# A change to a kernel

A Trainium2 kernel in raw Bass. Each change is traced through the code before it is run; then its result is given, and at the end why.

## The inputs

From the reference program:

~~~python
D_MODEL = 2048
BATCH = 1
SEQ = 512
DEPTH = 1
CHUNK = 64
HEAD_DIM = 64
SWA_Q_HEADS = D_MODEL // 128
SWA_KV_HEADS = SWA_Q_HEADS // 4
SWA_WINDOW = 128
SWA_WINDOW_CHUNKS = SWA_WINDOW // CHUNK
SB_HEADS = D_MODEL // 128
SB_BLOCK = 128
N_MEM = 256
X_HEADS = 4
X_HEAD_DIM = 128
FFN_HIDDEN = -(-8 * D_MODEL // 768) * 256
ROPE_THETA = 10000.0
NORM_EPS = 1e-6
NEG_INF = -1e30
SWA_Q_W = SWA_Q_HEADS * HEAD_DIM
SWA_KV_W = SWA_KV_HEADS * HEAD_DIM
SB_W = SB_HEADS * HEAD_DIM
IN_SPLITS = (SWA_Q_W, SWA_Q_W + SWA_KV_W, SWA_Q_W + 2 * SWA_KV_W,
             SWA_Q_W + 2 * SWA_KV_W + SB_W, SWA_Q_W + 2 * SWA_KV_W + 2 * SB_W)
IN_WIDTH = SWA_Q_W + 2 * SWA_KV_W + 3 * SB_W
kernel_name = "hybrid_swa_sink_stickbreaking_gated_block"
_drawn_inputs = setup_inputs
def setup_inputs(seed: int = 0) -> dict:
    key = jax.random.key(seed)
    ks = jax.random.split(key, 24)
    f32 = jnp.float32
    def w(k, shape, fan_in):
        return jax.random.normal(k, shape, f32) * (fan_in ** -0.5)
    def gain(k, shape):
        return 1.0 + 0.02 * jax.random.normal(k, shape, f32)
    x = jax.random.normal(ks[0], (BATCH, SEQ, D_MODEL), f32)
    mem = jax.random.normal(ks[1], (BATCH, N_MEM, D_MODEL), f32)
    offset = jax.random.randint(ks[2], (BATCH, 1), 0, 4096, dtype=jnp.int32)
    positions = (jnp.arange(SEQ, dtype=jnp.int32)[None, :] + offset).astype(jnp.int32)
    return {
        "x": x,
        "mem": mem,
        "positions": positions,
        "norm_mix_g": gain(ks[3], (DEPTH, D_MODEL)),
        "w_in": w(ks[4], (DEPTH, D_MODEL, IN_WIDTH), D_MODEL),
        "sinks": 0.5 * jax.random.normal(ks[5], (DEPTH, SWA_Q_HEADS), f32),
        "w_branch_a": w(ks[6], (DEPTH, SWA_Q_W, D_MODEL), SWA_Q_W),
        "w_branch_b": w(ks[7], (DEPTH, SB_W, D_MODEL), SB_W),
        "w_gate": w(ks[8], (DEPTH, D_MODEL, 2 * D_MODEL), D_MODEL),
        "b_gate": 0.02 * jax.random.normal(ks[9], (DEPTH, 2 * D_MODEL), f32),
        "w_out": w(ks[10], (DEPTH, D_MODEL, D_MODEL), D_MODEL),
        "norm_cross_g": gain(ks[11], (DEPTH, D_MODEL)),
        "norm_mem_g": gain(ks[12], (DEPTH, D_MODEL)),
        "w_xq": w(ks[13], (DEPTH, D_MODEL, X_HEADS * X_HEAD_DIM), D_MODEL),
        "w_xkv": w(ks[14], (DEPTH, D_MODEL, 2 * X_HEADS * X_HEAD_DIM), D_MODEL),
        "w_xo": w(ks[15], (DEPTH, X_HEADS * X_HEAD_DIM, D_MODEL), X_HEADS * X_HEAD_DIM),
        "norm_ffn_g": gain(ks[16], (DEPTH, D_MODEL)),
        "w_gu": w(ks[17], (DEPTH, D_MODEL, 2 * FFN_HIDDEN), D_MODEL),
        "w_down": w(ks[18], (DEPTH, FFN_HIDDEN, D_MODEL), FFN_HIDDEN),
        "final_norm_g": gain(ks[19], (D_MODEL,)),
    }
def setup_inputs(seed=0):
    import zlib
    import numpy as np
    out = dict(_drawn_inputs(seed))
    spreads = {}
    factors = {'norm_mix_g': 6.066,
     'sinks': 8.0,
     'b_gate': 8.0,
     'norm_cross_g': 8.0,
     'norm_mem_g': 8.0,
     'norm_ffn_g': 4.146,
     'final_norm_g': 2.915}
    for name, (base, spread) in spreads.items():
        noise = np.random.default_rng([zlib.crc32(name.encode()), seed]).standard_normal(out[name].shape)
        drawn = base * np.exp(spread * noise) if base else spread * noise
        out[name] = __import__('jax').numpy.asarray(drawn.astype(out[name].dtype))
    for name, factor in factors.items():
        out[name] = (out[name] * factor).astype(out[name].dtype)
    return out
~~~

## The kernel

This version passes the check below. Parts that the changes do not touch are left out, as marked.

~~~python
import numpy as np
from contextlib import ExitStack, contextmanager
import concourse.bass as bass
from concourse import mybir
P = 128
D = 2048
S = 512
KT = D // P
HD = 64
HALF = HD // 2
SWA_HEADS, SWA_KV = D // 128, D // 128 // 4
SWA_W, KV_W = SWA_HEADS * HD, SWA_KV * HD
# ... lines 13 to 38 left out
MIXES = (FFN // P - DIRECT) // 2
MIX_UNITS = 8
U_MIX = U_FFN + 4 * DIRECT
U_DOWN = U_MIX + MIX_UNITS * MIXES
# ... lines 43 to 69 left out
ROPED_FOR = tuple(max(ROPED.index(f"q{2 * d + 1}"), ROPED.index(f"k{2 * d // 4}")) + 1 for d in range(DUOS))
# ... lines 71 to 84 left out
READ_STEPS = 3
FREED_BY = {1: 1, 3: 2, 5: 3}
TOLD = (0, 2, 4)
INLINE = 10, 11
ORDER = [*INLINE, *(p for p in range(1, MIXES + 1) if p not in INLINE), 0]
UPS_STORED = [1 + sum(q not in INLINE for q in range(1, p + 1)) for p in range(MIXES + 1)]
# ... lines 91 to 93 left out
    def at(self, k=0):
# ... lines 95 to 111 left out
def block_kernel(nc, w, xT, xN, memT, params, rope_const, pos, out):
# ... lines 113 to 115 left out
    with ctx:
        def sb(name, shape, dt, stack=ctx):
            return stack.enter_context(nc.sbuf_tensor(name, shape, dt))
        def sem(name):
            return ctx.enter_context(nc.semaphore(name))
# ... lines 121 to 127 left out
        rstd = sb("rstd", [P, S], F32)
# ... lines 129 to 159 left out
        with ExitStack() as a:
            sb("place_of_t_hi", [P, KT, S], F32, a)
            cg = sb("cg", [P, 2, S], F32, a)
            cu = sb("cu", [P, 2, S], F32, a)
# ... lines 164 to 171 left out
            va = sb("va", [P, QT + SHIFTED, KV_W], F32, a)
            qa = sb("qa", [P, 8 * P], F32, a)
            pr = [sb(f"pr{n}", [P, 8, P], F32, a) for n in range(2)]
            stat_a = sb("stat_a", [P, 2, 6, 8], F32, a)
        mem_stat = sb("mem_stat", [P, NM], F32)
        qx = sb("qx", [P, XH, S], F32)
        with ExitStack() as a:
            mem = sb("mem", [P, KT, NM], F32, a)
        with ExitStack() as a:
            kx = sb("kx", [P, XH, NM], F32, a)
            vx = sb("vx", [P, 2, XH * XD], F32, a)
            s_x = sb("s_x", [P, 4, NM], F32, a)
            pt_x = sb("pt_x", [P, 2, S], F32, a)
        gt, sg = cg[:, 0, :], cu[:, 0, :]
        va_t = tuple(pr[0][:, 4 * n:4 * n + 4, :].rearrange("p a b -> p (a b)") for n in range(2))
        pos_t = qa[:, 0:S]
        gate_b, gate_a = (scaled, vt), (pos_t, rb)
        diag = sq_sum
        square_tmp = (gt, sg)
        acc = [ctx.enter_context(nc.psum_tensor(f"acc{n}", [P, S], F32)) for n in range(2)]
        both_ps = ctx.enter_context(nc.psum_tensor("ps", [P, 6 * S], F32))
        ps = [both_ps[:, 3 * S * n:3 * S * (n + 1)] for n in range(2)]
        raw_in = [sem(f"raw_in{n}") for n in range(RING)]
        hi_done, lo_done = sem("hi_done"), sem("lo_done")
        unit_done = sem("unit_done")
        half_done = sem("half_done")
        acc_free = sem("acc_free")
        par_in, pos_in, mem_in = sem("par_in"), sem("pos_in"), sem("mem_in")
        x_in = [sem(f"x_in{n}") for n in range(KT // X_TILES)]
        const_ready = sem("const_ready")
        x_tokens_in = [sem(f"x_tokens_in{t}") for t in range(QT)]
        token_squared, diag_ready, rstd_in = sem("token_squared"), sem("diag_ready"), sem("rstd_in")
        h_hi, h_lo = sem("h_hi"), sem("h_lo")
        mg_hi, mg_lo = sem("mg_hi"), sem("mg_lo")
        mem_hi, mem_lo = sem("mem_hi"), sem("mem_lo")
        cross_squared, cross_summed = sem("cross_squared"), sem("cross_summed")
        squared, squares_added = sem("squared"), sem("squares_added")
        sq_ready, sq_done = sem("sq_ready"), sem("sq_done")
        stat_done, std_ready, rstd_ready = sem("stat_done"), sem("std_ready"), sem("rstd_ready")
        z_done, a_turned, pv_done = sem("z_done"), sem("a_turned"), sem("pv_done")
        zb_ready, p_ready, sums_ready = sem("zb_ready"), sem("p_ready"), sem("sums_ready")
        soft_ready = sem("soft_ready")
        u_ready, a_ready, a_hi_done, a_lo_done = (sem(n) for n in ("u_ready", "a_ready", "a_hi_done", "a_lo_done"))
        o_hi_done = sem("o_hi_done")
        ps_free = sem("ps_free")
        qk_hi_done, qk_lo_done = sem("qk_hi_done"), sem("qk_lo_done")
        tr_done, v_hi_done, va_ready = sem("tr_done"), sem("v_hi_done"), sem("va_ready")
        sig_ready, mix_ready = sem("sig_ready"), sem("mix_ready")
        ang_ready, trig_ready = sem("ang_ready"), sem("trig_ready")
        rot_ready, qa_ready = sem("rot_ready"), sem("qa_ready")
        s_done, max_ready, exp_ready, prob_ready = (sem(n) for n in ("s_done", "max_ready", "exp_ready", "prob_ready"))
        ptr_done, pt_ready = sem("ptr_done"), sem("pt_ready")
        hid_hi, hid_lo = sem("hid_hi"), sem("hid_lo")
# ... lines 225 to 230 stand in the diff
        x_back = [sem(f"x_back{n}") for n in range(KT // X_TILES)]
        x_gained, t_made, t_hi_done, t_lo_done = (sem(n) for n in ("x_gained", "t_made", "t_hi_done", "t_lo_done"))
        sums_made = sem("sums_made")
        gated, hid_made, products_read = sem("gated"), sem("hid_made"), sem("products_read")
        products_done = sem("products_done")
        gate_t = nc.dram_tensor("gate_t", (FFN // P // 2, P, 2, S), F32).ap()
        up_t = nc.dram_tensor("up_t", (FFN // P // 2, P, 2, S), F32).ap()
        x_spill = nc.dram_tensor("x_spill", (P, KT, S), F32).ap()
        piece_done, gained = sem("piece_done"), sem("gained")
        out_ready, stored = sem("out_ready"), sem("stored")
        act_step, dve_step = sem("act_step"), sem("dve_step")
        def act_tile(k):
            return act_hi[:, k, :], act_lo[:, k, :]
        def hc_tile(k):
            return act_tile(k) if k < UK else (act2_hi[:, k - UK, :], act2_lo[:, k - UK, :])
        def o_tile(k):
            return o_hi[:, k, :], o_lo[:, k, :]
        def act2_tile(k):
            return act2_hi[:, k, :], act2_lo[:, k, :]
        mem_hi_v = act_hi[:, UK:KT, :].rearrange("p a (b n) -> p (a b) n", n=NM)
        mem_lo_v = act_lo[:, UK:KT, :].rearrange("p a (b n) -> p (a b) n", n=NM)
        def mem_tile(k):
            return mem_hi_v[:, k, :], mem_lo_v[:, k, :]
        def late_bank(i):
            n = i - FIRST_DONE
            return ps[0][:, S * n:S * (n + 1)] if n < 3 else ps[1][:, S * (n - 2):S * (n - 1)] if n < 5 else acc[n % 2] \
                if n < 7 else ps[0][:, 0:S]
        def f(ap):
            return ap.bitcast(F32)
        def blocks(ap):
# ... lines 261 to 266 stand in the diff
            return raw[:, 2 * (n % 4):2 * (n % 4) + 2, :].rearrange("p r (b c) -> p (r b) c", b=4)
        def mix_half(hi, n):
            if n % 3 == 0:
                return (wm_hi if hi else wm_lo)[:]
            ring = (w_hi if hi else w_lo)[:].rearrange("p r (b c) -> p (r b) c", b=4)
            return ring[:, 7 * (n % 3 - 1):7 * (n % 3), :]
        def hid_part(slot, b):
            return slice(UK + GROUP * slot + b, UK + GROUP * slot + b + 2)
        def sig_tmp(b):
            return (cg, cu)[b // 2][:]
        def bank(n, i):
            if i == 0:
                return acc[n][:]
            return both_ps[:, S * (i - 1):S * i]
        def two_banks(t, h):
            return both_ps[:, 2 * S * t:2 * S * (t + 1)].rearrange("p (a s) -> p a s", a=2)[:, :, SH * h:SH * (h + 1)]
        def swa_rows(d, hf, n):
            rows, bank = slice(HD * n, HD * n + HD), slice(S * n, S * (n + 1))
            return (rows, slice(2 * d, 2 * d + 2), slice(2 * P * hf, 2 * P * (hf + 1))), (rows, bank)
        block = ctx.enter_context(nc.Block())
        @block.sync
        def _(sp):
            def weights(n):
                if n >= RING:
                    sp.wait_ge(lo_done, n - RING + 1)
                sp.dma_start(raw[:, n % RING, :], w[n, :, :]).then_inc(raw_in[n % RING], 16)
            def features(c):
                part = slice(X_TILES * c, X_TILES * (c + 1))
                sp.dma_start(x[:, part, :], xT[:, part, :]).then_inc(x_in[c], 16)
            def tokens(t):
                sp.dma_start(x_tokens[:, t, :], xN[:, t, :]).then_inc(x_tokens_in[t], 16)
            weights(0)
            features(0)
            weights(1)
            weights(2)
            for c in range(1, 4):
                features(c)
            tokens(0)
            tokens(1)
            weights(3)
            features(4)
            features(5)
            tokens(2)
            features(6)
            features(7)
            weights(4)
            tokens(3)
            for n in range(RING + 1, 2 * RING):
                weights(n)
            def ring(first, end):
                with sp.Fori(first, end) as i:
                    for s in range(RING):
                        sp.wait_ge(lo_done, i * RING + (s - RING + 1))
                        sp.dma_start(raw[:, s, :], w[i * RING + s, :, :]).then_inc(raw_in[s], 16)
# ... lines 321 to 344 left out
            for n in range(MIX_UNITS * MIXES):
                if n == 2:
                    sp.wait_ge(unit_done, U_MIX - 1)
                elif n != 3:
# ... lines 349 to 351 left out
            def hidden_in(g, parts=range(0, GROUP, 2)):
                for b in parts:
# ... lines 354 to 356 left out
                    if g:
                        sp.wait_ge(up_stored, 16 * UPS_STORED[p])
# ... lines 359 to 375 left out
            for n in range(5, UNITS - U_DOWN):
                late_weights(n)
                if n < 8:
                    x_in_again(n)
                g, at = divmod(n - 5, KT // 2)
                if at == 0 and g and g + 1 < GROUPS:
                    sp.wait_ge(unit_done, U_DOWN + KT // 2 * g)
                    hidden_in(g + 1)
            for n, (h, first, end) in enumerate(SCALED):
                tiles_, cols = slice(first, end), slice(SH * h, SH * (h + 1))
                sp.wait_ge(out_ready, n + 1)
                sp.dma_start(out[tiles_, :, cols].rearrange("m p s -> p m s"), x[:, tiles_, cols]).then_inc(stored, 16)
            sp.wait_ge(stored, 16 * len(SCALED))
        @block.gpsimd
        def _(pool):
            step = Tally()
            def link(ins):
                ins.then_inc(sq_ready, 1)
                step.add()
                pool.wait_ge(sq_ready, step.at())
            link(nc.gpsimd.memset(ident[:], 0.0))
            link(nc.gpsimd.affine_select(out=ident[:], in_=ident[:], compare_op=ALU.not_equal, fill=1.0,
                                         base=0, pattern=[[-1, P]], channel_multiplier=1))
            nc.gpsimd.memset(ones[:], 1.0).then_inc(const_ready, 1)
            nc.gpsimd.memset(eps_t[:], EPS).then_inc(const_ready, 1)
            link(nc.gpsimd.memset(sb_mask[:], 0.0))
            for j in range(QT):
                d = sb_mask[:, SB_OFF[j]:SB_OFF[j] + P]
                last = nc.gpsimd.affine_select(out=d, in_=d, compare_op=ALU.is_gt, fill=NEG, base=0,
                                               pattern=[[1, P]], channel_multiplier=-1)
            last.then_inc(const_ready, 1)
            def squares(tile, tmp, total):
                link(nc.gpsimd.tensor_tensor(tmp, tile, tile, ALU.mult))
                link(nc.gpsimd.tensor_tensor(total, total, tmp, ALU.add))
            pool.wait_ge(mem_in, 16)
            link(nc.gpsimd.memset(mem_stat[:], 0.0))
            with repeat(pool, KT, [(step, 2)]) as m:
                squares(mem[:, m, :], rstd[:, 0:NM], mem_stat[:])
            nc.gpsimd.tensor_copy(mem_stat[:, 0:1], mem_stat[:, 0:1]).then_inc(sq_done, 1)
            pool.wait_ge(acc_free, A_OUT + KT + 1)
            link(nc.gpsimd.memset(sq_sum[:], 0.0))
            with repeat(pool, KT, [(step, 2)]) as m:
                pool.wait_ge(acc_free, m + (A_OUT + KT + 1))
                squares(x[:, m, :], rstd[:], sq_sum[:])
            nc.gpsimd.tensor_copy(sq_sum[:, 0:1], sq_sum[:, 0:1]).then_inc(sq_done, 1)
            pool.wait_ge(acc_free, A_XO + 1)
            link(nc.gpsimd.memset(sq_sum[:], 0.0))
            for m in range(KT):
                pool.wait_ge(cross_squared, m + 1)
                nc.gpsimd.tensor_tensor(sq_sum[:], sq_sum[:], square_tmp[m % 2], ALU.add)\
                    .then_inc(cross_summed, 1)
                pool.wait_ge(cross_summed, m + 1)
            for n in range(MIX_UNITS * MIXES):
                part = mix_raw(n)
                pool.wait_ge(mix_in[n % 4], 16 * (n // 4 + 1))
                link(nc.gpsimd.tensor_tensor(part[:, 4, :], part[:, 0, :], part[:, 1, :], ALU.subtract))
# ... lines 432 to 437 stand in the diff
                    hidden = over_lo[:, tiles_, :]
                    pool.wait_ge(sig_made, len(INLINE) + 2 * (g - 1) + b // 2 + 1)
                    link(nc.gpsimd.tensor_tensor(hidden, hidden, sig_tmp(b), ALU.mult))
                    pool.wait_ge(up_scaled, 2 * (g - 1) + b // 2 + 1)
                    nc.gpsimd.tensor_tensor(hidden, hidden, over_hi[:, tiles_, :], ALU.mult).then_inc(hid_mixed, 1)
        @block.scalar
        def _(act):
            act.dma_start(par[:], params).then_inc(par_in, 16)
            hd, step, pair, out_no, tr = Tally(), Tally(), Tally(), Tally(), Tally()
            def link(ins):
                ins.then_inc(act_step, 1)
                step.add()
                act.wait_ge(act_step, step.at())
            converted = Tally()
            def convert(ahead=RING - 1):
                s = converted.n % RING
                loop = [(i, st // RING) for i, st in converted.loops]
                turn = converted.n // RING + 1 - (MIX_UNITS * MIXES // RING if converted.n >= U_DOWN else 0)
                for i, st in loop:
                    turn = i * st + turn
                act.wait_ge(raw_in[s], turn * 16)
                if converted.loops or converted.n >= RING:
                    act.wait_ge(unit_done, converted.at(-ahead))
                nc.scalar.activation(w_hi[:, s, :], raw[:, s, :], ACT.Copy).then_inc(hi_done, 1)
                converted.add()
            def units(n=1):
                for _ in range(n):
                    convert()
            def token_square(t):
                act.wait_ge(x_tokens_in[t], 16)
                nc.scalar.activation(x_tokens[:, t, :], x_tokens[:, t, :], ACT.Square,
                                     accum_out=token_stat[:, 0, t:t + 1]).then_inc(token_squared, 1)
            nc.scalar.preload_act_table_set("sqrt_and_others")
            convert()
            act.wait_ge(par_in, 16)
            for m in range(KT):
                if m % X_TILES == 0:
                    act.wait_ge(x_in[m // X_TILES], 16)
                nc.scalar.activation(act_hi[:, m, :], x[:, m, :], ACT.Copy,
                                     scale=par[:, G_MIX + m:G_MIX + m + 1]).then_inc(h_hi, 1)
                if m == X_TILES - 1:
                    units(2)
                if m == UK - 1:
                    token_square(0)
                    token_square(1)
                    units()
                if m == UK + 3:
                    token_square(2)
            units()
            token_square(3)
            act.wait_ge(token_squared, QT)
            act.wait_ge(const_ready, 3)
            nc.scalar.activation(token_stat[:, 1, :], token_stat[:, 0, :], ACT.Sqrt, bias=eps_t[:, 0:1],
# ... lines 491 to 544 left out
            nc.scalar.activation(rstd[:], ps[0][:, 0:S], ACT.Copy).then_inc(rstd_in, 1)
# ... lines 546 to 686 left out
            std(2, ps[0], rstd, S)
# ... lines 688 to 743 left out
                    act.wait_ge(sums_made, i + 1)
                    act.wait_ge(unit_done, converted.n - 2)
                    nc.scalar.activation(mix_half(True, i), mix_raw(i)[:, 1:8, :], ACT.Copy).then_inc(hi_done, 1)
                    converted.add()
            def store_gate(p):
                act.dma_start(gate_t[p, :, :, :], cg[:]).then_inc(gate_stored, 16)
            def store_up(p):
                act.dma_start(up_t[p, :, :, :], cu[:]).then_inc(up_stored, 16)
            def direct_copy(dst):
                act.wait_ge(unit_done, U_FFN + 2 * (out_no.n - A_FFN + 1))
                out_no.add()
                nc.scalar.activation(dst, acc[(out_no.n - 1) % 2][:], ACT.Copy).then_inc(acc_free, 1)
            def hidden_high(slot, b):
                part = hid_part(slot, b)
                act.wait_ge(hid_mixed, mixed_no.at(1))
                mixed_no.add()
                nc.scalar.activation(act_hi[:, part, :], over_lo[:, part, :], ACT.Copy).then_inc(hid_hi, 1)
            def sigmoid_high(slot, b):
                if b == 0:
                    act.wait_ge(gate_stored, 16 * (MIXES + 1))
                else:
                    act.wait_ge(up_stored, 16 * UPS_STORED[MIXES])
                act.wait_ge(gate_scaled, sig_no.at(1))
                nc.scalar.activation(sig_tmp(b), over_lo[:, hid_part(slot, b), :], ACT.Sigmoid).then_inc(sig_made, 1)
                sig_no.add()
            mixed_no, sig_no = Tally(), Tally(len(INLINE))
            units()
            act.wait_ge(h_lo, 3 * KT)
            act.wait_ge(x_spilled[0], 64)
            x_gain([*range(4), *range(UK, UK + 4)])
            act.wait_ge(x_spilled[1], 64)
            x_gain([*range(4, UK), *range(UK + 4, KT)])
            act.wait_ge(cross_summed, KT)
            direct_copy(cg[:, 0, :])
            units()
            std(4, ps[0], rstd, S)
            nc.scalar.preload_act_table_set("sigmoid_and_others")
            mixed_high(0)
            units()
            mixed_high(1)
            units()
            direct_copy(cu[:, 0, :])
            units()
            mix_convert()
            direct_copy(cg[:, 1, :])
            mix_convert()
            direct_copy(cu[:, 1, :])
            act.wait_ge(acc_free, A_DOWN)
            store_gate(0)
            store_up(0)
            mix_convert(3)
            for p in range(1, MIXES + 1):
                inline, last = p in INLINE, p == MIXES
                mix_convert(2)
                if inline:
                    mix_convert()
                    act.wait_ge(gate_scaled, INLINE.index(p) + 1)
                    nc.scalar.activation(cu[:], cg[:], ACT.Sigmoid).then_inc(sig_made, 1)
                else:
                    act.wait_ge(products_read, READ_STEPS * (2 * p - 1))
                    store_gate(p)
                if last:
                    mix_convert()
                    for b in range(0, GROUP, 2):
                        if b:
                            convert(1)
                        act.wait_ge(hid_in_first[b // 2], 16)
                        nc.scalar.activation(act_hi[:, hid_part(0, b), :], over_lo[:, hid_part(0, b), :], ACT.Copy)\
                            .then_inc(hid_hi, 1)
                    convert(1)
                    convert(2)
                else:
                    mix_convert(4)
                if inline:
                    act.wait_ge(hid_made, INLINE.index(p) + 1)
                    store_gate(p)
                else:
                    act.wait_ge(products_read, READ_STEPS * 2 * p)
                    store_up(p)
                if not last:
                    mix_convert(1 if inline else 2)
            def group(slot):
                units(3)
                sigmoid_high(slot, 0)
                units()
                hidden_high(slot, 0)
                units()
                sigmoid_high(slot, 2)
                units()
                hidden_high(slot, 2)
                units(2)
            def final_piece(i):
                read_out()
                if 2 < i < ALL_DONE:
                    act.wait_ge(squares_added, i - 2 - (i > FIRST_DONE))
                m, cols = PIECES[i]
                dst = square_tmp[i % 2] if i else sq_sum
                nc.scalar.activation(dst[:, cols], x[:, m, cols], ACT.Square).then_inc(squared, 1)
                act.wait_ge(squared, i + 1)
                nc.scalar.activation(x[:, m, cols], x[:, m, cols], ACT.Copy,
                                     scale=par[:, G_FINAL + m:G_FINAL + m + 1]).then_inc(gained, 1)
            def final_std(h):
                cols = slice(SH * h, SH * (h + 1))
                act.wait_ge(stat_done, 5 + h)
                nc.scalar.activation(rstd[:, cols], ps[1][:, cols], ACT.Sqrt, bias=eps_t[:, 0:1],
                                     scale=1.0 / D).then_inc(std_ready, 1)
            with repeat(act, (GROUPS - 1) // 2, [(converted, KT), (mixed_no, 4), (sig_no, 4)]):
                group(1)
                group(0)
            out_no.add(KT * (GROUPS - 1))
            nc.scalar.preload_act_table_set("sqrt_and_others")
            for i in range(ALL_DONE):
# ... lines 856 to 863 left out
        def _(dve):
            hd, step, pair, out_no, tr, sig = Tally(), Tally(), Tally(), Tally(), Tally(), Tally()
            converted, swa, hid = Tally(), Tally(), Tally()
            def link(ins):
                ins.then_inc(dve_step, 1)
                step.add()
                dve.wait_ge(dve_step, step.at())
# ... lines 871 to 886 left out
            def scale_out(dst, k=2):
                unit.add(k)
                dve.wait_ge(unit_done, unit.at())
                nc.vector.tensor_tensor(dst, output()[:], rstd[:], ALU.mult).then_inc(acc_free, 1)
# ... lines 891 to 896 left out
            def x_low(dst, hi, m, gain):
                dve.wait_ge(h_hi, h.at(1))
                nc.vector.scalar_tensor_tensor(dst, x[:, m, :], par[:, bass.ds(m + gain, 1)], f(hi),
                                               ALU.mult, ALU.subtract).then_inc(h_lo, 1)
# ... lines 901 to 911 left out
            for t in range(QT):
                last = nc.vector.tensor_scalar(diag[:, P * t:P * (t + 1)], ident[:], token_stat[:, 2, t:t + 1], None,
                                               ALU.mult)
            last.then_inc(diag_ready, 1)
            units(2)
            def z_out(n):
                dve.wait_ge(z_done, hd.at(1 + n))
                nc.vector.scalar_tensor_tensor(zb[n][:], ps[n][:, 0:SB_COLS], HD ** -0.5, sb_mask[:],
                                               ALU.mult, ALU.add).then_inc(zb_ready, 1)
# ... lines 921 to 924 left out
            def running_sum(n):
                dve.wait_ge(p_ready, hd.at(1 + n))
                for at, length in zip(SB_OFF, SB_LEN):
                    cols = slice(at, at + length)
                    last = nc.vector.tensor_tensor_scan(pf[n][:, cols], ones[:, 0:1].broadcast_to([P, length]),
                                                        pf[n][:, cols], 0.0, ALU.mult, ALU.add)
# ... lines 931 to 996 left out
            nc.vector.tensor_tensor(scaled[:], ps[1][:, 0:S], rstd[:], ALU.mult).then_inc(acc_free, 1)
# ... lines 998 to 1011 left out
            def gates(gate_tiles, first_pass):
                def branches(m, last=False):
                    for b in range(2):
# ... lines 1015 to 1023 left out
                        nc.vector.tensor_tensor(dst if first_pass else g, output()[:], g, ALU.mult)\
# ... lines 1025 to 1055 left out
            link(nc.vector.tensor_scalar(sin_t[:], sin_t[:], rc[:, 0:1], None, ALU.mult))
            link(nc.vector.tensor_scalar(pos_t, sin_t[:], 1 / (2 * np.pi), None, ALU.mult))
            link(nc.vector.tensor_scalar(pos_t, pos_t, ROUND, None, ALU.add))
            link(nc.vector.tensor_scalar(pos_t, pos_t, -ROUND, None, ALU.add))
            for c in TWO_PI:
                link(nc.vector.scalar_tensor_tensor(sin_t[:], pos_t, -c, sin_t[:], ALU.mult, ALU.add))
            link(nc.vector.tensor_scalar(cos_t[:], sin_t[:], np.pi / 2, None, ALU.add))
            link(nc.vector.tensor_scalar(pos_t, cos_t[:], np.pi, -2 * np.pi, ALU.is_gt, ALU.mult))
# ... lines 1064 to 1066 left out
            def rope(r):
# ... lines 1068 to 1078 left out
                link(nc.vector.tensor_tensor(dst, chunks(output()), chunks(cos_t), ALU.mult))
                nc.vector.tensor_tensor(rb[:], rb[:], sin_t[:], ALU.mult).then_inc(acc_free, 1)
# ... lines 1081 to 1086 left out
            def swa_max(d, hf):
# ... lines 1088 to 1093 left out
                for n in range(2):
                    sink = SINK + 2 * d + n
                    last = nc.vector.tensor_scalar(st[:, 0, 4 * n:4 * n + 4], st[:, 0, 4 * n:4 * n + 4],
                                                   HD ** -0.5, par[:, sink:sink + 1], ALU.mult, ALU.max)
                link(last)
                link(nc.vector.tensor_scalar(st[:, 1, :], st[:, 0, :], -1.0, None, ALU.mult))
# ... lines 1100 to 1104 left out
            def swa_prob(d, hf):
# ... lines 1106 to 1109 left out
                nc.vector.tensor_tensor(pr[hf][:], ps[hf][:, 0:2 * S].rearrange("p (b k) -> p b k", b=8),
                                        st[:, 5, :].unsqueeze(2).broadcast_to([P, 8, P]), ALU.mult)\
# ... lines 1112 to 1126 left out
            link(nc.vector.scalar_tensor_tensor(sin_t[:], sin_t[:], rc[:, 1:2], rstd[:], ALU.mult, ALU.mult))
            link(nc.vector.tensor_tensor(cos_t[:], cos_t[:], rstd[:], ALU.mult))
# ... lines 1129 to 1187 left out
            def mem_low(first, n):
                for m in range(first, first + n):
                    dve.wait_ge(mem_hi, m + 1)
                    nc.vector.scalar_tensor_tensor(mem_lo_v[:, m, :], mem[:, m, :], par[:, G_MEM + m:G_MEM + m + 1],
                                                   f(mem_hi_v[:, m, :]), ALU.mult, ALU.subtract).then_inc(mem_lo, 1)
# ... lines 1193 to 1196 left out
            rstd_of(2, rstd, S)
            scale_out(qx[:, 0, :])
            units(2)
            def kv_out(dst):
                unit.add(2)
                dve.wait_ge(unit_done, unit.at())
                nc.vector.tensor_tensor(dst, output()[:, 0:NM], mem_stat[:], ALU.mult).then_inc(acc_free, 1)
# ... lines 1204 to 1211 left out
            def x_max(n):
# ... lines 1213 to 1215 left out
                nc.vector.tensor_scalar(stat_x[:, 1, :], stat_x[:, 0, :], -XD ** -0.5, None, ALU.mult)\
                    .then_inc(max_ready, 1)
            def x_prob(n):
                dve.wait_ge(exp_ready, swa.at(1))
                link(nc.vector.reciprocal(stat_x[:, 0, :], stat_x[:, 2, :]))
                nc.vector.tensor_tensor(s_x[:], s_x[:], stat_x[:, 0, :].unsqueeze(2).broadcast_to([P, 4, NM]),
                                        ALU.mult).then_inc(prob_ready, 1)
# ... lines 1223 to 1261 left out
                    unit.add()
                else:
                    units()
            x_low(act_lo[:, KT - 1, :], act_hi[:, KT - 1, :], KT - 1, G_FFN)
            half = Tally(KT // 2)
            def mixed_sums(c):
                b11, b12, b21, b22 = (x[:, UK * k + 4 * c:UK * k + 4 * c + 4, SH * t:SH * (t + 1)]
                                      for k in range(2) for t in range(2))
                dve.wait_ge(x_gained, UK * (c + 1))
                link(nc.vector.tensor_tensor(b22, b12, b22, ALU.subtract))
                link(nc.vector.tensor_tensor(b12, b12, b11, ALU.subtract))
                link(nc.vector.tensor_tensor(b11, b11, b22, ALU.subtract))
                nc.vector.tensor_tensor(b21, b21, b11, ALU.subtract).then_inc(t_made, 1)
            def mixed_low(c):
                for n, m in enumerate((4 * c, 4 * c + 2, UK + 4 * c, UK + 4 * c + 2)):
                    dve.wait_ge(t_hi_done, 4 * c + n + 1)
                    nc.vector.tensor_tensor(t_lo[:, m:m + 2, :], x[:, m:m + 2, :], f(t_hi[:, m:m + 2, :]),
                                            ALU.subtract).then_inc(t_lo_done, 1)
            def mix_low(n=1):
                for _ in range(n):
                    i = converted.n - U_MIX
                    dve.wait_ge(hi_done, converted.n + 1)
                    nc.vector.tensor_tensor(mix_half(False, i), mix_raw(i)[:, 1:8, :], f(mix_half(True, i)),
                                            ALU.subtract).then_inc(lo_done, 1)
                    converted.add()
            def hidden_low(slot, b):
                part = hid_part(slot, b)
                dve.wait_ge(hid_hi, hid.at(1))
                nc.vector.tensor_tensor(act_lo[:, part, :], over_lo[:, part, :], f(act_hi[:, part, :]), ALU.subtract)\
                    .then_inc(hid_lo, 1)
                hid.add()
            def read_products(g, dst, between=lambda: None):
                n = g % 2
                out = blocks(dst[:])
                def freed(ins):
                    ins.then_inc(products_read, 1)
                    read.add()
                    dve.wait_ge(products_read, read.n)
                def half(i, h):
                    return bank(n, i)[:, SH * h:SH * (h + 1)]
                def added(to, base, product, told=link):
                    link(nc.vector.tensor_tensor(to, product(1), base, ALU.add))
                    told(nc.vector.tensor_tensor(to, product(0), to, ALU.add))
                both_tiles = [P, 2, SH]
                dve.wait_ge(products_done, len(TOLD) * g + 1)
                link(nc.vector.tensor_copy(out[:, 1, :], half(0, 1)))
                link(nc.vector.tensor_tensor(out[:, 1, :], half(0, 0), out[:, 1, :], ALU.add))
                dve.wait_ge(products_done, len(TOLD) * g + 2)
                added(out[:, 0:4:3, :], out[:, 1:2, :].broadcast_to(both_tiles), lambda h: two_banks(0, h), freed)
                dve.wait_ge(products_done, len(TOLD) * g + 3)
                added(out[:, 1:3, :], out[:, 3:4, :].broadcast_to(both_tiles), lambda h: two_banks(1, h))
                added(out[:, 3, :], out[:, 2, :], lambda h: half(3, h), freed)
                between()
# ... lines 1315 to 1321 stand in the diff
                    if i > 1:
                        dve.wait_ge(squares_added, i - 1 - (i >= FIRST_DONE))
                    cols = PIECES[i][1]
                    nc.vector.tensor_tensor(sq_sum[:, cols], sq_sum[:, cols], square_tmp[i % 2][:, cols], ALU.add)\
                        .then_inc(squares_added, 1)
            def add_piece(i):
                m, cols = PIECES[i]
                dve.wait_ge(piece_done, i - WHOLE + 1)
                src = output() if i < FIRST_DONE else late_bank(i)
                if i >= FIRST_DONE:
                    out_no.add()
                nc.vector.tensor_tensor(x[:, m, cols], x[:, m, cols], src[:, 0:SH], ALU.add).then_inc(acc_free, 1)
                add_final_square(i - 1)
            def final_rstd(h):
                cols = slice(SH * h, SH * (h + 1))
                dve.wait_ge(std_ready, 5 + h)
                nc.vector.reciprocal(rstd[:, cols], rstd[:, cols]).then_inc(rstd_ready, 1)
                dve.wait_ge(rstd_ready, 5 + h)
            def final_scale(n):
                h, first, end = SCALED[n]
                tiles_, cols = slice(first, end), slice(SH * h, SH * (h + 1))
                last = max(i for i, (m, part) in enumerate(PIECES) if first <= m < end
                           and part in (slice(0, S), cols))
                dve.wait_ge(gained, last + 1)
                nc.vector.tensor_tensor(x[:, tiles_, cols], x[:, tiles_, cols],
                                        rstd[:, cols].unsqueeze(1).broadcast_to([P, end - first, SH]), ALU.mult)\
                    .then_inc(out_ready, 1)
            def first_addition():
                units()
                dve.wait_ge(x_back[0], 16)
                dve.wait_ge(half_done, half.at(1))
                add_out(0)
            def down(m, last=False, first=False, between=lambda: None):
                if not (first and m == 0):
                    units()
                if first:
                    dve.wait_ge(x_back[m // X_TILES], 16)
                if not (first and m == 0):
                    dve.wait_ge(half_done, half.at(1))
                    add_out(m)
                if last:
                    add_final_square(m - 1)
                between()
                dve.wait_ge(unit_done, unit.at(1))
                add_out(m + 1)
                if last:
                    add_final_square(m)
                unit.add()
                half.add()
                if first and m == 0:
                    units()
            units()
            mixed_sums(0)
            units()
            mixed_sums(1)
            units()
            mixed_low(0)
            units()
            mixed_low(1)
            units()
            unit.add(4 * DIRECT)
            out_no.add(2 * DIRECT)
            mix_low()
            rstd_of(4, rstd, S)
            mix_low(4)
            for p in range(1, MIXES + 1):
                inline, last = p in INLINE, p == MIXES
# ... lines 1389 to 1402 stand in the diff
                    hidden_low(0, 2)
# ... lines 1404 to 1416 stand in the diff
                def times_rstd(over_, b, told):
                    tiles_ = over_[:, hid_part(slot, b), :]
                    nc.vector.tensor_tensor(tiles_, tiles_, both, ALU.mult).then_inc(told, 1)
                def next_group(n):
                    if n == 1:
                        dve.wait_ge(hid_in[slot], arrived[slot].at(64))
                        arrived[slot].add(64)
                    if n in (1, 3):
                        times_rstd(over_lo, n - 1, gate_scaled)
                    elif n in (2, 4):
                        times_rstd(over_hi, n - 2, up_scaled)
                    elif n in (5, 6):
                        hidden_low(slot, 2 * (n - 5))
                for n in range(KT // 2):
                    down(2 * n, first=first, between=units if first and n == 0 else lambda: next_group(n))
            arrived = Tally(), Tally()
            per_group = [(converted, KT), (unit, KT), (out_no, 2 * KT), (half, KT), (hid, GROUP), (arrived[0], 64),
                         (arrived[1], 64)]
            middle(1, True)
            middle(0)
            with repeat(dve, (GROUPS - 3) // 2, per_group):
                middle(1)
                middle(0)
            for n in range(WHOLE // 2):
                down(2 * n, last=True)
            for i in range(WHOLE, FIRST_DONE + 1):
                if i == WHOLE + 2:
                    units()
                add_piece(i)
            final_rstd(0)
            for i in range(FIRST_DONE + 1, ALL_DONE):
                add_piece(i)
                if i in (FIRST_DONE + 2, FIRST_DONE + 4):
                    final_scale((i - FIRST_DONE) // 2 - 1)
            assert out_no.n == A_LAST and unit.n == UNITS - SPLIT and converted.n == UNITS
            final_scale(2)
            final_rstd(1)
            for n in range(3, len(SCALED)):
                final_scale(n)
        @block.tensor
        def _(pe):
            u, out_no, hd, tr, swa = Tally(), Tally(), Tally(), Tally(), Tally()
            half, hid = Tally(), Tally()
            def output():
                a = acc[out_no.n % 2]
                if out_no.loops or out_no.n >= 2:
                    pe.wait_ge(acc_free, out_no.at(-1))
                out_no.add()
                return a
            def unit(dst, tiles, start, stop, arrive=None):
                s = u.n % RING
                pe.wait_ge(lo_done, u.at(1))
                for k, (ah, al) in enumerate(tiles):
                    if arrive:
# ... lines 1471 to 1477 left out
            def two_outputs(tile=act2_tile, banks=None):
# ... lines 1479 to 1482 left out
                for n, k in order:
                    if k == 0:
                        dst[n] = output()[:]
                        if banks:
                            pe.wait_ge(products_read, banks[n])
# ... lines 1488 to 1782 left out
            def mix_unit(g, c):
# ... lines 1784 to 1786 left out
                for at, (w_block, kind, (ks, toks)) in enumerate(PRODUCTS):
                    dst = bank(g % 2, at)
                    if c == 0 and g and at in FREED_BY:
                        pe.wait_ge(products_read, READ_STEPS * (g - 1) + FREED_BY[at])
# ... lines 1791 to 1821 left out
            def pieces():
                for i in range(WHOLE, ALL_DONE):
                    m, cols = PIECES[i]
                    n, b = divmod(m - WHOLE, 2)
# ... lines 1826 to 1853 left out
            down(0, split.at(), banks=(READ_STEPS * (2 * MIXES - 2) + 1, READ_STEPS * (2 * MIXES - 1) + 1))
# ... lines 1855 to 1910 left out
def kernel(x, mem, positions, norm_mix_g, w_in, sinks, w_branch_a, w_branch_b, w_gate, b_gate, w_out,
# ... lines 1912 to 1924 left out
    arrays = {
# ... lines 1926 to 1931 left out
        "pos": np.broadcast_to(a["positions"].astype(np.int32)[:, ::-1], (P, S)),
# ... lines 1933 to 1940 left out
~~~

## The check

Each version is built for the chip and then run in the instruction-level simulator with its race detector on. The run must end, and the outputs must be finite and agree with the reference within bounds. A version can fail by a data race, a semaphore race, a deadlock, NaN or inf, wrong values, a read of memory that it has not written, or a refusal by the build. The simulator fills memory that was never written with NaN and refuses most reads of bytes that still belong to an earlier tile.

## Change 1, to the kernel above

~~~diff
--- before.py
+++ after.py
@@ -225,6 +225,7 @@
         gate_stored, up_stored = sem("gate_stored"), sem("up_stored")
         mix_in = [sem(f"mix_in{n}") for n in range(4)]
         gate_scaled, up_scaled, sig_made, hid_mixed = (sem(n) for n in ("gate_scaled", "up_scaled", "sig_made", "hid_mixed"))
+        sig_used = sem("sig_used")
         hid_in_first = [sem(f"hid_in_first{n}") for n in range(2)]
         hid_in = [sem(f"hid_in{n}") for n in range(2)]
         x_spilled = [sem(f"x_spilled{n}") for n in range(2)]
@@ -261,6 +262,7 @@
             return ap.rearrange("p a (h s) -> p (a h) s", h=2)
         def hid_tile(slot, k):
             return act_tile(UK + GROUP * slot + k)
+        both = rstd[:].unsqueeze(1).broadcast_to([P, 2, S])
         def mix_raw(n):
             if n % 4 >= 2:
                 return (over_lo, over_hi)[n % 4 - 2][:, 0:UK, SH:S]
@@ -432,6 +434,21 @@
                 link(nc.gpsimd.tensor_tensor(part[:, 5:7, :], part[:, 0:5:4, :],
                                              part[:, 3:4, :].broadcast_to([P, 2, 2 * P]), ALU.add))
                 nc.gpsimd.tensor_tensor(part[:, 7, :], part[:, 2, :], part[:, 6, :], ALU.subtract).then_inc(sums_made, 1)
+                p, at = divmod(n - 7, MIX_UNITS)
+                if p + 1 in INLINE:
+                    k = INLINE.index(p + 1)
+                    if at == 0:
+                        pool.wait_ge(products_read, READ_STEPS * (2 * p + 1))
+                        nc.gpsimd.tensor_tensor(cg[:], cg[:], both, ALU.mult).then_inc(gate_scaled, 1)
+                    if at == 1:
+                        pool.wait_ge(sig_made, k + 1)
+                        nc.gpsimd.tensor_tensor(cg[:], cg[:], cu[:], ALU.mult).then_inc(sig_used, 1)
+                    if at == 2:
+                        pool.wait_ge(sig_used, k + 1)
+                        link(nc.gpsimd.tensor_tensor(cg[:], cg[:], both, ALU.mult))
+                    if at == 4:
+                        pool.wait_ge(products_read, READ_STEPS * (2 * p + 2))
+                        nc.gpsimd.tensor_tensor(cg[:], cg[:], cu[:], ALU.mult).then_inc(hid_made, 1)
             for g in range(1, GROUPS):
                 for b in range(0, GROUP, 2):
                     tiles_ = hid_part(g % 2, b)
@@ -1315,7 +1332,6 @@
                 dve.wait_ge(unit_done, U_MIX + 4 * (g + 1))
                 added(out[:, 1:3, :], out[:, 1:3, :], lambda h: two_banks(2, h), freed)
             read = Tally()
-            both = rstd[:].unsqueeze(1).broadcast_to([P, 2, S])
             def add_final_square(i):
                 if 1 <= i < ALL_DONE - 1 and i != FIRST_DONE - 1:
                     dve.wait_ge(squared, i + 1)
@@ -1389,14 +1405,7 @@
                 dve.wait_ge(gate_stored, 16 * p)
                 read_products(2 * p - 2, cg)
                 mix_low(2)
-                if inline:
-                    mix_low()
-                    dve.wait_ge(up_stored, 16 * UPS_STORED[p - 1])
-                    nc.vector.tensor_tensor(cg[:], cg[:], both, ALU.mult).then_inc(gate_scaled, 1)
-                    dve.wait_ge(sig_made, INLINE.index(p) + 1)
-                    link(nc.vector.tensor_tensor(cg[:], cg[:], cu[:], ALU.mult))
-                else:
-                    mix_low()
+                mix_low()
                 if last:
                     hidden_low(0, 0)
                     units()
@@ -1404,13 +1413,10 @@
                 else:
                     mix_low()
                 dve.wait_ge(up_stored, 16 * UPS_STORED[p - 1])
+                if inline:
+                    dve.wait_ge(sig_used, INLINE.index(p) + 1)
                 read_products(2 * p - 1, cu, first_addition if last else lambda: None)
-                if inline:
-                    mix_low(3)
-                    link(nc.vector.tensor_tensor(cg[:], cg[:], cu[:], ALU.mult))
-                    nc.vector.tensor_tensor(cg[:], cg[:], both, ALU.mult).then_inc(hid_made, 1)
-                    mix_low()
-                elif not last:
+                if not last:
                     mix_low(4)
             unit.add(MIX_UNITS * MIXES)
             def middle(slot, first=False):
~~~

### Trace

1. Hunks in order.
 - Semaphores: adds `sig_used`.
 - `both`: the broadcast view of `rstd`, `[P, 2, S]`, moves from the vector body to the shared part; the old definition is deleted in a later hunk.
 - Pool mix loop: for `p + 1 in INLINE`, adds four multiplies on `cg` with `both` or `cu`; they wait on `products_read`, `sig_made`, `sig_used` and increment `gate_scaled`, `sig_used`, `hid_made`.
 - Vector, first half of a pair: the inline branch (`mix_low`, the `up_stored` wait, the scale, the `sig_made` wait, the sigmoid product) becomes a plain `mix_low()`.
 - Vector, second half: adds a `sig_used` wait before `read_products(2 * p - 1, cu, ...)`, removes the two final products, and makes `mix_low(4)` common.

2. Pool indices. `p, at = divmod(n - 7, MIX_UNITS)`. For n = 0..6, p = -1 and p + 1 = 0, which is not in `INLINE = 10, 11`. At n = 7, p + 1 = 1, nothing happens. At n = 79, p = 9 and at = 0; n = 80, 81, 83 give at = 1, 2, 4. For pair 11 the trips are n = 87, 88, 89, 91. With `FFN = 5632` and pair 0 covering the two direct tiles, MIXES is 21, so the loop ends at n = 167, p + 1 = 21, outside `INLINE`. All eight operations are issued once.

3. Do the `products_read` values match? Each `read_products` makes three `freed` increments. Pair 10 reads g = 18 into `cg` and g = 19 into `cu`. The pool waits 3 * 19 = 57 at n = 79 and 3 * 20 = 60 at n = 83. The last `freed` sits on the last addition of the call, and the earlier ones are linked before it, so 57 means `cg` is complete and 60 means `cu` is complete. Pair 11 needs 63 and 66, which the formula gives.

4. Does the chain deadlock? ACT has converted 5 + 8 * 9 = 77 mix units when pair 10 starts; `mix_convert(2)` and the inline `mix_convert()` reach unit 79. That needs `sums_made` 80, which the pool increments at n = 79 before its wait for 57. The wait for 57 needs units 72 to 75, whose low halves DVE made earlier. Then `gate_scaled` 1 releases the sigmoid, `sig_made` 1 releases the pool at n = 80.
 DVE has done 77 low halves, then 2, 1, 1, up to unit 80. Unit 80's high half comes after the sigmoid in ACT's `mix_convert(4)`, and its sums were issued before the pool's wait on `sig_made`. DVE then waits `sig_used` 1, given at n = 80. Reading g = 19 raises `products_read` to 60, which also frees the banks for unit 80. ACT's unit 83 waits for unit 80 by `unit_done`, which follows from that read. The sums for 83 precede the pool's wait for 60. `hid_made` 1 then releases `store_gate(10)`. No circle appears.

5. Order among the pool's own operations on `cg`. At n = 80 it waits on `sig_made`, which follows the sigmoid, which follows `gate_scaled` from n = 79. At n = 81 it waits on `sig_used`, the completion of the previous product. At n = 83 the n = 81 product is already covered by `link`. The Trainium skill's GPSIMD page warns that consecutive Pool instructions do not synchronise the cores; here each step has a completion wait, so that warning is met. The values also agree: scaled gate, times sigmoid, times `rstd`, times the raw up sum.

6. Is `rstd` settled when the pool reads `both`? `rstd_of(4, rstd, S)` is on DVE before every pair, and `products_read` 57 comes from later DVE instructions ordered by their links. The operands are SBUF, so GPSIMD may read them. The zero-step middle dimension leaves the partition dimension alone.

7. Now `cu`. The removed inline block had `dve.wait_ge(up_stored, 16 * UPS_STORED[p - 1])` ahead of the `gate_scaled` increment. What did it protect? For p = 10, the preceding pair 9 ends on ACT with `store_up(9)`, `act.dma_start(up_t[p, :, :, :], cu[:])`, a DMA that reads `cu`. The next writer of `cu` is ACT's own `nc.scalar.activation(cu[:], cg[:], ACT.Sigmoid)` in pair 10. In the old order, DVE saw `up_stored` reach 16 * UPS_STORED[9] before it let `gate_scaled` rise, so the sigmoid was ordered after the store.

8. Does any remaining wait order them? UPS_STORED[9] = 1 + 9 = 10, so completion of `store_up(9)` is `up_stored` 160.
 - ACT between the store and the sigmoid: `mix_convert(2)` after the store, then `mix_convert(2)`, `mix_convert()`, whose printed waits are `sums_made` and `unit_done`, then `gate_scaled` 1.
 - Pool: `gate_scaled` comes after `mix_in`, the sums links and `products_read` 57. None concerns `up_stored`.
 - DVE before 57: in pair 9 it waited `16 * UPS_STORED[8]` = 144, covering stores up to pair 8. In pair 10 it waits `gate_stored` 160, which covers `store_gate(9)`, a different DMA that ACT issued earlier than `store_up(9)`.
 - DVE's surviving wait for 160 stands after `read_products(18, cg)` and the `mix_low` calls, before the read into `cu`. The low half of unit 80 there even needs a conversion that ACT issues after the sigmoid, so this wait comes behind the sigmoid rather than ahead of it.
 - SP: lines 349 to 351 of the mix weight loads are left out. The `hidden_in` wait on `up_stored` that is printed is not shown in this path.

9. Could ACT's issue order be enough? The DMA is started from ACT and the activation is a later engine instruction. The Trainium skill's DMA page makes the completion semaphore the ordering a kernel author has; transfers run on the DMA engines after issue. So the reads of `cu` by `store_up(9)` and the sigmoid's write are unordered. Five large conversions usually give the store time to finish, but that is timing, and values may well stay right. A race detector sees two accesses to the same `cu` bytes with no ordering.

10. Pair 11, briefly. Pair 10 does not store `cu`, and DVE had its 160 wait in pair 10 before the `cu` read, so `store_up(9)` is past. The pool's reading of `cu` at n = 83 precedes `hid_made` 1, which ACT waited on before the second sigmoid. `cg` is rewritten by `read_products(20, cg)` only after `gate_stored` 176, after `store_gate(10)`. DVE's write to `cu` follows `sig_used`. The exposure is only at pair 10.

11. Is `gate_scaled` safe with two producers? The pool gives 1 and 2; DVE's `times_rstd` follows in the groups, long after DVE's `gate_stored` waits that depend on both `hid_made` values. No increment can be mistaken.

12. Weighing: counts, values and progress hold. The forecast is a data race on `cu` in pair 10, between the sigmoid's write and the still unacknowledged read by `store_up(9)`, because the moved `up_stored` wait no longer stands ahead of `gate_scaled`. The only reserve is the left-out SP lines, which could carry an unseen ordering.

Verdict before the run: it fails with a data race (chance of passing: 9 in 100).

### Result

The version failed with a data race.

~~~text
RaceCondition: Single-core race (core 0)
WRITE(cu) without proper synchronization with prior op READ(cu) that updates up_stored to 160, but this WRITE only waited on up_stored >= 144. The prior op is SDMA packets on HWDGE queue of Activation (qActDynamicHW) engines 0,1,2,3,4,5,6,7,8,9,10,11,12,13,14,15 (#22 on engine 0).
Prior Instruction I-3969 : ACT DMACopy wait:S[products_read]>=54 out=[dt.float32@up_t_set+1179648:[[1024, 128], [1, 1024]]] in=[dt.float32@cu_set:[[1024, 128], [1, 1024]]] queue=qActDynamicHW mode=Copy oob_is_err=True cce_op=AluOpType.bypass single_packet=False ant_dge_precooked=True  update:S[up_stored]+=16
Current Instruction I-3986 : ACT Activation wait:S[gate_scaled]>=1 out=[dt.float32@cu_set:[[1024, 128], [1, 1024]]] in=[dt.float32@cg_set:[[1024, 128], [1, 1024]], 0, 1, 0] func=ActivationFunctionType.Sigmoid  update:S[sig_made]++1
~~~

## Trying a fix

Steps 7 and 8 found it: the message's READ is `store_up(9)`, finishing at `up_stored` 160; the WRITE is pair 10's sigmoid, backed only by DVE's older 144. The sigmoid itself needs 160 counted; ACT is the writer, and `gate_scaled` can stay on the pool.

~~~diff
--- before.py
+++ after.py
@@ -815,4 +815,5 @@
                 if inline:
                     mix_convert()
+                    act.wait_ge(up_stored, 16 * UPS_STORED[p - 1])
                     act.wait_ge(gate_scaled, INLINE.index(p) + 1)
                     nc.scalar.activation(cu[:], cg[:], ACT.Sigmoid).then_inc(sig_made, 1)
~~~

ACT now waits for 160 before either sigmoid. `store_up(9)` is issued earlier on ACT and needs only `products_read` 54, so no circle forms; for pair 11 `UPS_STORED[10]` is also 10, already reached. The next up store is issued later by ACT, so its increment follows the wait. The pool's accesses to `cg` and `cu` stay chained. The remaining risk is a hidden fault resting on left-out lines; the balance favours a pass. Chance of passing: 89 in 100.

The patched version passed the check.

The run confirms that ordering ACT's overwrite of `cu` after the store clears the race and blocks nothing; the patched version was not run on a chip. It cures the fault, and all four multiplies stay on the pool. It restores the order the passing kernel had; in pair 11 the count is already reached. The same wait on the pool before its first multiply would, by the code, also order the sigmoid.

## Why change 1 failed

The deciding rule is on the Trainium skill's DMA page: data movement is known to be finished only once the completion semaphore has its full increment. Issue from ACT gives no such order. Before the change, DVE's wait stood ahead of the multiply that raised `gate_scaled`, so the order reached ACT through that semaphore.

On a chip the store could pick up sigmoid values and spoil `up_t` for pair 9. Five conversions stand between the store and the sigmoid, but none of their printed waits counts the store. The failing version was not run on a chip.

The trace in hindsight. The forecast was right by the true cause. Steps 7 to 9 decided it.

Recounted and matching: 57, 60, 63 and 66 for `products_read`; 77 units converted before pair 10; units 72 to 75 for g = 18; `gate_stored` 160 and 176; `UPS_STORED[9]` = 10.

Step 8 and the last step left open the unprinted SP lines, which might have held an ordering; the message settles that they do not. The 21 mixes in step 2 rest on an unprinted `DIRECT`, though the 22 pairs of `gate_t` support two direct tiles. The absence of deadlock (step 4) and the safe pool chain (step 5) fit the patched version's pass.

To carry over. When an instruction moves to another engine and its increment goes with it, list every wait that stood ahead of that increment. For each access that relied on such a wait, here ACT's overwrite of a buffer that a DMA may still be reading, check that some chain of waits still orders it.
